# A change to a kernel

A Trainium2 kernel in Tile. Each change is traced through the code before it is run; then its result is given, and at the end why.

## The inputs

From the reference program:

~~~python
D_MODEL = 1024
BATCH = 1
SEQ = 128
DEPTH = 2
DEC_BATCH = 1
DEC_SEQ = 1024
PAST_LEN = 128
GRID_W = 64
N_ATT = (DEPTH + 1) // 2
N_CONV = DEPTH // 2
H_DIFF = 4
DH_DIFF = 64
DIFF_QK = H_DIFF * 2 * DH_DIFF
DIFF_V = H_DIFF * 2 * DH_DIFF
H_MLA = 8
Q_LORA = 256
KV_LORA = 128
QK_NOPE = 64
QK_ROPE = 32
V_MLA = 64
ATT_IN = 2 * DIFF_QK + DIFF_V + Q_LORA + KV_LORA + QK_ROPE
ATT_SPLITS = [DIFF_QK, 2 * DIFF_QK, 2 * DIFF_QK + DIFF_V, 2 * DIFF_QK + DIFF_V + Q_LORA,
              2 * DIFF_QK + DIFF_V + Q_LORA + KV_LORA]
ATT_OUT = DIFF_V + H_MLA * V_MLA
CONV_CH = 512
CONV_WIDTH = 31
POOL_CH = 512
POOL_WINDOWS = (2, 4, 8, 16)
POOL_GROUPS = len(POOL_WINDOWS)
POOL_GC = POOL_CH // POOL_GROUPS
CONV_IN = 2 * CONV_CH + POOL_CH
CONV_OUT = CONV_CH + POOL_CH
D_FF = 4 * D_MODEL
ROPE_BASE = 10000.0
Q_BLOCK = 128
NORM_EPS = 1e-5
DEEPNORM_ALPHA = (2 * DEPTH) ** 0.25
DEEPNORM_BETA = (8 * DEPTH) ** -0.25
kernel_name = 'hybrid_diffattn_mla_conformer_pool_dit'
~~~

The reference program's inputs, by name, type and shape:

~~~text
x_prompt: float32 [1, 128, 1024]
x_sample: float32 [1, 1024, 1024]
cache_diff_k: float32 [1, 1, 128, 4, 128]
cache_diff_v: float32 [1, 1, 128, 4, 128]
cache_mla_ckv: float32 [1, 1, 128, 128]
cache_mla_krope: float32 [1, 1, 128, 32]
c: float32 [1, 1024]
c_ctx: float32 [1024]
w_ada: float32 [2, 1024, 6144]
b_ada: float32 [2, 6144]
ln_mix_g: float32 [2, 1024]
ln_mix_b: float32 [2, 1024]
ln_mlp_g: float32 [2, 1024]
ln_mlp_b: float32 [2, 1024]
w_mlp_in: float32 [2, 1024, 4096]
w_mlp_out: float32 [2, 4096, 1024]
w_att_in: float32 [1, 1024, 1952]
w_uq: float32 [1, 256, 768]
w_ukv: float32 [1, 128, 1024]
q_norm_g: float32 [1, 256]
kv_norm_g: float32 [1, 128]
lam_q1: float32 [1, 64]
lam_k1: float32 [1, 64]
lam_q2: float32 [1, 64]
lam_k2: float32 [1, 64]
diff_norm_g: float32 [1, 128]
w_att_out: float32 [1, 1024, 1024]
w_conv_in: float32 [1, 1024, 1536]
conv_w: float32 [1, 31, 512]
conv_b: float32 [1, 512]
conv_norm_g: float32 [1, 512]
conv_norm_b: float32 [1, 512]
w_pool: float32 [1, 4, 128, 128]
pool_scale: float32 [1, 512]
w_conv_out: float32 [1, 1024, 1024]
~~~

## The kernel

This version passes the check below. Parts that the changes do not touch are left out, as marked.

~~~python
import math
from contextlib import ExitStack, contextmanager
import numpy as np
import concourse.bass as bass
import concourse.tile as tile
from concourse import mybir
from concourse.masks import make_identity
from concourse._compat import with_exitstack
F32 = mybir.dt.float32
F32R = mybir.dt.float32r
AF = mybir.ActivationFunctionType
ALU = mybir.AluOpType
# ... lines 13 to 28 left out
CW = 31
PADL = 15
POOLW = (2, 4, 8, 16)
def rope_table():
# ... lines 33 to 38 left out
    for half in (16, 8):
        r, c = ang(row, half).astype(np.float64), ang(col, half).astype(np.float64)
        outs.append(np.concatenate([np.cos(r), np.cos(r), np.cos(c), np.cos(c)], 1))
        outs.append(np.concatenate([-np.sin(r), np.sin(r), -np.sin(c), np.sin(c)], 1))
    return np.concatenate(outs, 1).astype(np.float32)
def pool_table():
    out = np.zeros((4, 4, 8), np.float32)
    for g, w in enumerate(POOLW):
        for e, (n, t0) in enumerate(((SEQ_S, 0), (SEQ_S, SEQ_S - 8), (P, 0), (P, P - 8))):
            t = np.arange(t0, t0 + 8)
            lo = np.maximum(t - w // 2, 0)
# ... lines 50 to 56 stand in the diff
    PE, ACT, DVE, POOL, SP = nc.tensor, nc.scalar, nc.vector, nc.gpsimd, nc.sync
    ST = {"a": ACT, "p": POOL, "s": SP}[CFG["st"]]
    LD = {"a": ACT, "p": POOL, "s": SP}[CFG["ld"]]
    dbg = dbg or {}
    def hi(eng, out, src):
        if eng == "a":
            ACT.copy(out, src)
        elif eng == "p":
            POOL.tensor_scalar(out, src, 1.0, 0.0, op0=ALU.mult, op1=ALU.add)
        else:
            DVE.tensor_copy(out, src)
    def lo(eng, out, src, h):
# ... lines 69 to 76 left out
    class Pipe:
        def __init__(self):
            self.gens = []
        def add(self, g, skip=0):
            if next(g, self) is not self:
                self.gens.append([g, skip])
        def step(self):
            left = []
            for it in self.gens:
# ... lines 86 to 89 left out
                left.append(it)
# ... lines 91 to 94 left out
    def run_all(g):
        for _ in g:
            pass
    class Order:
# ... lines 99 to 101 left out
        def __init__(self, bufs, rings={}):
# ... lines 103 to 110 left out
        def has(self, op):
            for b in op["take"]:
                if b in self.free:
                    if self.free[b] < op["take"].count(b):
                        return False
                else:
                    _, r, ids, _ = self.slots(b)
# ... lines 118 to 120 left out
        def take(self, op):
            for b in op["take"]:
# ... lines 123 to 135 left out
        def add(self, eng, ns, fn, deps=(), take=(), give=(), prio=None):
            op = dict(eng=eng, ns=ns, fn=fn, need=[d for d in deps if d is not None], take=take, give=give,
                      prio=(len(self.ops) if prio is None else prio, len(self.ops)), end=None)
            self.ops.append(op)
            return op
        def ready(self, op):
# ... lines 142 to 144 left out
        def emit(self, spare=None):
            todo = {}
            for op in sorted(self.ops, key=lambda p: p["prio"]):
                todo.setdefault(op["eng"], []).append(op)
            until = {e: 0 for e in todo}
            now, done, left = 0, [], len(self.ops)
            while left:
# ... lines 152 to 156 left out
                for e, ops in todo.items():
                    if until[e] > now:
                        later.append(until[e])
                        continue
                    for op in ops[: self.AHEAD]:
                        at = self.ready(op)
                        if at is None:
                            continue
                        if at > now:
                            later.append(at)
                            continue
                        if any(b in short for b in op["take"]) or not self.has(op):
                            short.update(op["take"])
# ... lines 170 to 177 left out
                    self.take(op)
                    op["end"] = until[e] = now + op["ns"]
                    done.append(op)
                    later.append(op["end"])
                    op["fn"]()
                if spare:
                    later.append(now + 100)
# ... lines 185 to 193 left out
    big = ctx.enter_context(tc.tile_pool(name="big", bufs=6))
    rawp = ctx.enter_context(tc.tile_pool(name="rawp", bufs=2))
    def raw_tile(name):
        return rawp.tile([P, 1024], F32, tag="raw", name=name)
    def phase(es, side):
        def mk(nm, b, **k):
            if "space" not in k:
                k["side"] = side
            return es.enter_context(tc.tile_pool(name=nm, bufs=b, reuse_waits="tile", **k))
        return mk
    wcount = [0]
    def load_w(src, pool, mid=None, engs=("a", "v"), name="w", keep=None, kept=None):
        n = wcount[0]
        wcount[0] += 1
        raw = raw_tile(f"raw{n}")
# ... lines 209 to 211 left out
        hi(engs[0], w[:, 0], raw)
        if kept is not None:
            SP.dma_start(out=w[:, 1].bitcast(F32), in_=kept)
        else:
            lo(engs[1], w[:, 1], raw, w[:, 0])
# ... lines 217 to 281 left out
        DVE.tensor_tensor(out=lpr, in0=lq[:, 0::2, :], in1=lq[:, 1::2, :], op=ALU.mult)
        ls = sp.tile([P, 2], F32, name="ls")
        DVE.tensor_reduce(out=ls, in_=lpr, axis=AX.X, op=ALU.add)
        le = sp.tile([P, 2], F32, name="le")
        ACT.activation(le, ls, AF.Exp)
        DVE.tensor_tensor(out=lam, in0=le[:, 0:1], in1=le[:, 1:2], op=ALU.subtract)
        DVE.tensor_scalar(lam, lam, float(LAM_INIT), None, op0=ALU.add)
# ... lines 289 to 292 left out
    def ada(l, s, h, sp, psm, pst, engs, raws=None, rb=3, ab_=1, between=None):
        c0 = s * D + h * 512
        def raw_half(name):
            return raws.tile([P, 1024], F32, tag="raw", bufs=rb, name=name) if raws else raw_tile(name)
# ... lines 297 to 302 left out
        for k2 in range(4):
# ... lines 304 to 308 left out
            for _ in range(CFG["bt"]) if between else ():
# ... lines 310 to 332 left out
        for c in range(2) if off_pe else ():
            parts = raw_half(f"ap{l}{s}{h}{c}").rearrange("p (i n) -> p i n", i=2).bitcast(F32R)
            hi("a", parts[:, 0], acc[:, c])
            lo(CFG["qe"][2], parts[:, 1], acc[:, c], parts[:, 0])
            for i in range(2):
                PE.matmul(ps[:2, :], pick[:, c, :], parts[:, i], start=c == 0 and i == 0 and not on_pe, stop=c == 1 and i == 1)
        am = sp.tile([P, 512], F32, tag="am", bufs=ab_, name=f"am{l}{s}{h}")[:2]
        hi(CFG["qe"][3], am, ps[:2, :])
# ... lines 341 to 348 left out
        DVE.tensor_tensor(out=mt[:, :, 4 * h : 4 * h + 4], in0=pt[:, :8].rearrange("p (k c) -> p c k", k=4), in1=b, op=ALU.add)
# ... lines 350 to 355 left out
    ab = {}
    def make_ab(key, l, s_sh, s_sc, ln):
        A = const.tile([P, 2, KD], F32, name=f"A{key}")
        B = const.tile([P, 2, KD], F32, name=f"B{key}")
        DVE.tensor_scalar(A, mods[l, s_sc], 1.0, None, op0=ALU.add)
# ... lines 361 to 368 left out
        ab[key] = (A, B)
    def make_xm(key, n, src, tmp, pst, engs=("p", "v"), xb=3):
        A, B = ab[key]
        xh = big.tile([P, KD, 384], F32R, tag="big", name=f"xh_{key}{n}")
        xl = big.tile([P, KD, 384], F32R, tag="big", name=f"xl_{key}{n}")
        segs = [(0, 384, 0)] if n < 2 else [(0, 256, 0), (256, 384, 1)]
        for k in range(KD):
# ... lines 376 to 378 left out
            t = tmp.tile([P, 384], F32, tag="xt", bufs=xb, name=f"xm_{key}{n}{k}")
            for s0, s1, c in segs:
                ACT.activation(t[:, s0:s1], ps[:, s0:s1], AF.Identity, scale=A[:, c, k : k + 1], bias=B[:, c, k : k + 1])
            hi(engs[0], xh[:, k, :], t)
            lo(engs[1], xl[:, k, :], t, xh[:, k, :])
# ... lines 384 to 388 left out
        st = sp.tile([P, 2, 6], F32, tag="bst", name=f"bst{i}")
# ... lines 390 to 431 left out
        DVE.tensor_tensor(out=t1, in0=src, in1=cos, op=ALU.mult)
# ... lines 433 to 439 left out
    def load_section(wpl, c0, n, raws=None, engs=("a", "v")):
        out = []
        for k2 in range(4):
            i = wcount[0]
            wcount[0] += 1
            raw = raws.tile([P, 1024], F32, tag="raw", bufs=8, name=f"raw{i}") if raws else raw_tile(f"raw{i}")
            rv = raw.rearrange("p (m n) -> p m n", m=2)[:, :, :n]
            SP.dma_start(out=rv, in_=a["w_att_in"][0][k2 * 256 : (k2 + 1) * 256, c0 : c0 + n].rearrange("(m p) n -> p m n", p=P))
            for m in range(2):
                w = wpl.tile([P, 2, 512], F32R, tag="w", name=f"wa{i}{m}")
                hi(engs[0], w[:, 0, :n], rv[:, m])
                lo(engs[1], w[:, 1, :n], rv[:, m], w[:, 0, :n])
                out.append(w)
        return out
    def att_in_phase(x, es, wpl, ws):
        with es:
# ... lines 456 to 460 left out
            late = phase(first, "left")("ai_late", 1)
# ... lines 462 to 471 left out
            wuq = late.tile([P, 2, 2, 768], F32R, name="wuq")
            for k in range(2):
                raw = tmp.tile([P, 1024], F32, tag="qs", name=f"rawuq{k}")
                SP.dma_start(out=raw[:, :768], in_=a["w_uq"][0, k * P : (k + 1) * P, :])
                hi("a", wuq[:, 0, k, :], raw[:, :768])
                lo("v", wuq[:, 1, k, :], raw[:, :768], wuq[:, 0, k, :])
            wkv = late.tile([P, 2, 2, 512], F32R, name="wkv")
# ... lines 479 to 491 left out
            def mla_v(t, slot):
                c0 = {**{i: i * P for i in range(NS)}, "ctx": SEQ_S, "prompt": TOK}[slot]
                ps = psu.tile([P, 512], F32, tag="mm", name=f"mv{slot}")
                mm3(ps, [ckvT[:, i, c0 : c0 + P] for i in range(2)], [wkv[:, i, 1, :] for i in range(2)], True, True)
                if slot == "prompt":
                    vmp = tmp.tile([P, 512], F32, tag="stg", bufs=CFG["stg"], name="vmp")
# ... lines 498 to 511 left out
            ck = tmp.tile([P, 512], F32, tag="stg", bufs=CFG["stg"], name="ck")
            SP.dma_start(out=ck, in_=a["cache_diff_k"][0, 0].rearrange("t h d -> t (h d)"))
            cv = tmp.tile([P, 512], F32, tag="stg", bufs=CFG["stg"], name="cv")
# ... lines 515 to 521 left out
            kc = tmp.tile([P, 512], F32, tag="stg", bufs=CFG["stg"], name="kc")
# ... lines 523 to 537 left out
            kpp = late.tile([P, P], F32, name="kpp")
            def project(ws, t, n, name):
                ps = (psu if name == "sec_q" and t % 2 else psm).tile([P, 512], F32, tag="mm", name=f"{name}{t}")
# ... lines 541 to 543 left out
            def sec_a(t, ps):
# ... lines 545 to 590 left out
                for hf in range(2):
                    pq = psu.tile([P, 512], F32, tag="mm", name=f"uq{t}{hf}")
                    for k in range(2):
                        mm3(pq[:, :384], [cq[:, i, k * P : (k + 1) * P] for i in range(2)],
                            [wuq[:, i, k, hf * 384 : (hf + 1) * 384] for i in range(2)], k == 0, k == 1)
                    ACT.activation(qs[:, hf * 4 : hf * 4 + 4, 0:96], pq[:, :384].rearrange("p (h e) -> p h e", h=4), AF.Copy, scale=-(96 ** -0.5))
# ... lines 597 to 602 left out
                for hf in range(2):
                    pq = pst.tile([P, 512], F32, tag="t", name=f"qmt{t}{hf}")
# ... lines 605 to 612 left out
                        st = tmp.tile([P, 512], F32, tag="stg", bufs=CFG["stg"], name=f"qmp{hf}")
# ... lines 614 to 634 left out
                    so = tmp.tile([P, 4, P], F32, tag="stg", bufs=CFG["stg"], name=f"{nm}o{t}{g}")
# ... lines 636 to 651 left out
                    kp = tmp.tile([P, 512], F32, tag="stg", bufs=CFG["stg"], name="kprm")
# ... lines 653 to 660 left out
                so = tmp.tile([P, 512], F32, tag="stg", bufs=CFG["stg"], name=f"pro{slot}")
                DVE.tensor_copy(so, pt)
                ST.dma_start(out=pd_d[:, slot, :], in_=so)
            def sec_v(t, ps):
# ... lines 665 to 668 left out
                else:
                    vp = tmp.tile([P, 512], F32, tag="stg", bufs=CFG["stg"], name="vprm")
# ... lines 671 to 674 left out
            def sec_q(t, ps):
                qv = qx.tile([P, 512], F32, tag="qraw", name=f"qraw{t}")
                ACT.activation(qv, ps, AF.Copy, scale=-0.125)
                if t < NS:
                    rq = tmp.tile([P, 8, 64], F32, tag="rop", name=f"rq{t}")
# ... lines 680 to 696 left out
                    ps = psu.tile([P, 512], F32, tag="mm", name=f"mk{pair}{n}")
# ... lines 698 to 702 left out
                ps = psu.tile([P, 512], F32, tag="mm", name=f"mkp{pair}")
# ... lines 704 to 712 left out
            qx = pool("ai_qx", CFG["qx"])
# ... lines 714 to 723 left out
    def attention_phase():
        ot = [[big.tile([P, KD, 384], F32R, tag="big", name=f"o{part}{n}") for part in range(2)] for n in range(3)]
        with ExitStack() as es:
# ... lines 727 to 730 left out
            vp = pool("at_v", 2)
# ... lines 732 to 736 left out
            def o_parts(k, rows, tok0, n, eh, el, f32src):
                done = 0
                while done < n:
                    c, off = divmod(tok0 + done, 384)
                    m = min(n - done, 384 - off)
                    oh, ol = ot[c][0][rows, k, off : off + m], ot[c][1][rows, k, off : off + m]
# ... lines 743 to 837 left out
            class PromptDiff(Prompt):
# ... lines 839 to 849 left out
                def plan(self, od, pr, after):
# ... lines 851 to 854 left out
                    def out():
                        self.ou = ep.tile([P, TOK], F32, tag="e", name="pdou")[:, :512]
                        DVE.tensor_copy(self.ou, self.po)
                    def parts(f):
                        for h in range(HD):
                            o_parts(h, slice(0, P), SEQ_S, P, "a" if f else None, None if f else "v", self.ou[:, h * P : (h + 1) * P])
# ... lines 861 to 882 left out
                        def out(g=g):
                            self.f = sp.tile([P, 2, P], F32, tag="pmv", bufs=1, name=f"pmv{g}")
                            for j in range(2):
                                ACT.copy(self.f[64 * j : 64 * j + 64], self.po[:64].rearrange("p (a j n) -> p j a n", a=2, j=2)[:, j])
# ... lines 887 to 891 left out
            class Unit:
# ... lines 893 to 904 left out
                def plan_tr(self, od, pr, ready, av_ns):
# ... lines 906 to 916 left out
                    if self.j:
                        for g in range(3):
                            a = od.add("pe", av_ns[g], lambda g=g: self.av(g), self.pair.ends if g == 0 else [a],
                                       take=("t",) if g == 0 else (), give=("pt", "pt"), prio=pr + pri["AV"] + g)
# ... lines 921 to 942 left out
            class DiffUnit(Unit):
# ... lines 944 to 950 left out
                def plan(self, od, n):
# ... lines 952 to 960 left out
                    if self.j:
                        o = od.add("a", 330, self.out, [self.last_av], give=("t",), prio=pr + self.pri["O"])
                        self.pair.head.outs.append(o)
                        if self.pr == 3:
                            hd = self.pair.head
                            w = DiffNorm(lambda: hd.ou, SEQ_S, self.h, lambda: hd.sums).plan(od, hd.outs, pr + self.pri["N"])
                            od.add("p", 4600, lambda: o_put(self.h, slice(0, P), 0, None, SEQ_S, ("p", "p"), hd.ou), [w], prio=pr + self.pri["N"] + 205)
# ... lines 968 to 998 left out
                def out(self):
                    pr, hd = self.pr, self.pair.head
                    ACT.copy(hd.ou[:, pr * 256 : (pr + 1) * 256], self.pair.po[:, :256])
            class MlaUnit(Unit):
                pri = CFG["mpri"]
                lo_pool = CFG["mlp"]
# ... lines 1005 to 1008 left out
                def plan(self, od, n):
                    pr = 100 * n
                    sc = []
                    for c in range(3):
                        sc.append(od.add("pe", 519, lambda c=c: self.score(c), sc[-1:], take=("s",) if c == 0 else (), prio=pr + self.pri["S"] + c))
                    self.scored = sc[-1]
                    mx = od.add("v", 1350, self.maxes, sc, prio=pr + self.pri["MX"])
                    ex = od.add("a", 1420, self.exps, [mx], take=("e",), give=("s",), prio=pr + self.pri["EX"])
                    self.plan_tr(od, pr, ex, (710, 710, 710))
                    if self.j:
                        hd = self.pair.head
                        o = od.add("a", 370, self.out0, [self.last_av], prio=pr + self.pri["O"])
                        hd.outs.append(od.add("v", 430, self.out1, [o], give=("t",), prio=pr + self.pri["O"] + 1))
                        if self.pr == 3:
                            hd.norm_plan(od, pr + self.pri["N"])
# ... lines 1024 to 1050 left out
            class Head:
# ... lines 1052 to 1067 left out
                def norm_plan(self, od, pr):
                    w = od.add("v", 170, self.recips, self.outs, prio=pr)
                    w = od.add("v", 1300, self.diag, [w], take=("e",), prio=pr + 1)
                    for c in range(2):
                        b = od.add("pe", 870, lambda c=c: self.spread(c), [w], take=("t",), give=("e",) if c else (), prio=pr + 2 + c)
# ... lines 1073 to 1078 left out
            def load_head(i):
                hd = heads[i]
                hd.sums = sp.tile([P, 8], F32, tag="sums", bufs=3, name=f"sums{i}")
                if i < HD:
# ... lines 1083 to 1090 left out
                    hd.v = vp.tile([P, NK, 2, P], F32R, tag="v", name=f"v{h}")
                    SP.dma_start(out=hd.v.bitcast(F32), in_=vd_d[:, h])
                    hd.ou = raw_tile(f"ou{h}")
                else:
# ... lines 1095 to 1102 left out
                    if h % 2 == 0:
                        vt[0] = vp.tile([P, 2, NK, 2, 64], F32R, tag="v", name=f"vm{h}")
# ... lines 1105 to 1108 left out
            for i in range(HD + HM):
                for pr in range(4):
# ... lines 1111 to 1113 left out
                    pairs.append(p)
# ... lines 1115 to 1136 left out
            for prompt, n in zip((PromptDiff(), PromptMla()), CFG["pn"]):
# ... lines 1138 to 1140 left out
            with tc.manual_schedule(engines={mybir.EngineType.PE, mybir.EngineType.Activation, mybir.EngineType.DVE, mybir.EngineType.Pool}):
                od.emit()
        return ot
    def out_phase(l, ot, w_name, x_first, key, before=None):
        with ExitStack() as es:
# ... lines 1146 to 1151 left out
            def load(wpl, k):
                w[k] = load_w(a[w_name][0, k * P : (k + 1) * P, :], wpl, engs=("a", CFG["wo"][ks.index(k)]), name="wo")
            def product(t):
                pp = psm if l == 0 or t % 3 < 2 else psx
                pss = [pp.tile([P, 512], F32, tag="mm", name=f"op{l}{t}{h}") for h in range(2)]
# ... lines 1157 to 1161 left out
            if l == 0:
# ... lines 1163 to 1168 left out
                for i, k in enumerate(ks):
                    load(wp if i < 4 else wpl, k)
# ... lines 1171 to 1189 left out
            def tail(t, pss):
# ... lines 1191 to 1203 left out
                norm_tile(r, sp, f"o{l}{t}", on_act=CFG["op_act"])
                ST.dma_start(out=xres_d[t], in_=r)
                rs[t] = r
                if t % 3 == 2:
                    yield
                    x.append(make_xm(key, t // 3, rs, tmp, pst, engs=CFG["op_xm"], xb=CFG["oxb"]))
            for t in range(NT):
                pss = first[t] if t in first else product(t)
                if l == 0 and t in CFG["oa"]:
                    pipe.add(ada(0, 5, CFG["oa"].index(t), adp, (psa, "t"), (psa, "t"), CFG["ae"][3], adp), CFG["al"])
# ... lines 1214 to 1217 left out
    def mlp_phase(l, x, key, uy=None, cvs=None):
        last = l == 1
        NCH = FF // 256
        LAG = CFG["lag"] if uy else NCH
        with ExitStack() as es:
# ... lines 1223 to 1226 left out
            hp = pool("ml_h", 1)
# ... lines 1228 to 1238 left out
            for i in range(4):
                hp.tile([P, 2, 2, 384], F32R, tag=f"h{3 - i if l else i}", name=f"h{l}_{i}")
            turn = [0]
            def next_pool():
                turn[0] += 1
                return wl if turn[0] % 3 == 1 else wp
# ... lines 1245 to 1256 left out
            def m1(c, n, w):
                ht = hp.tile([P, 2, 2, 384], F32R, tag=f"h{hcount[0] % 4}", name=f"h{l}{c}{n}")
                hcount[0] += 1
                for m in range(2):
                    ps = ps1.tile([P, 512], F32, tag="mm", name=f"m1{l}{c}{n}{m}")
                    for k in range(KD):
                        wt = w[k // 4]
                        cols = slice((k % 4) * 256 + m * P, (k % 4) * 256 + (m + 1) * P)
                        mm3(ps[:, :384], [wt[:, i, cols] for i in range(2)], [x[n][i][:, k, :] for i in range(2)], k == 0, k == KD - 1)
# ... lines 1266 to 1271 left out
            RQ = CFG["rq"][l]
            def m2(c, t, hw, gs=None, quarters=None):
# ... lines 1274 to 1276 left out
                for h in range(2):
                    hs = slice(h * 512, (h + 1) * 512)
                    ps = ps2.tile([P, 512], F32, tag="mm", name=f"m2{l}{c}{t}{h}")
# ... lines 1280 to 1292 left out
            for n in range(3):
                with prio(CFG["m1_prio"][n]):
# ... lines 1295 to 1319 left out
            def finish(t, lt):
                dst = (o["y_sample"][0, t * P : (t + 1) * P, :] if t < NS else o["y_prompt"][0]) if last else xres_d[t]
                if last and t in CFG["fin_v"]:
# ... lines 1323 to 1330 left out
                if last:
                    (POOL if t < CFG["fin_pool"] else DVE).tensor_tensor(out=y[t], in0=y[t], in1=lt[:, 0, :], op=ALU.mult)
                    POOL.tensor_tensor(out=y[t], in0=y[t], in1=lt[:, 1, :], op=ALU.add)
                ST.dma_start(out=dst, in_=y[t])
            adas = [(*ls, h) for ls in (((1, 5),) if last else ((1, 0), (1, 1), (1, 2), (1, 3), (1, 4))) for h in range(2)]
# ... lines 1336 to 1344 left out
            for c in range(NCH - 1):
                if adas:
                    pipe.add(ada(*adas.pop(0), adp, (pst, "t"), (pst, "t"), CFG["ae"][2]))
                elif c == RQ and not last:
# ... lines 1349 to 1360 left out
                if end:
                    w2n = load2(c + 1)
                    if last:
                        tl = big.tile([P, 3, D], F32, tag="big", name="tail")
# ... lines 1365 to 1370 left out
                for n in range(3 if c < LAG else 2):
# ... lines 1372 to 1376 left out
                    if end:
                        hw.append((hts.pop((c + 1, n)), w2n))
                    if end and n == 2:
                        prompt_residual(xr8)
                    for t in CFG["eo"] if end and n == 2 else range(3 * n, 3 * n + 3):
# ... lines 1382 to 1386 left out
                    if end:
# ... lines 1388 to 1391 left out
                        if gp is None and not uy:
                            gp = hp.tile([P, 1536], F32, tag=f"h{3 * (c + 1) % 4}", name="gp")[:, :D]
                            load_bc(gp, gate_d[l, 5][1])
                        if not last:
                            x_next.append(make_xm(key, n, y, tmp, pst, engs=CFG["xm_engs"] if n < 2 else CFG["xm_last"]))
# ... lines 1397 to 1401 left out
            for c in range(LAG, NCH, 2):
# ... lines 1403 to 1406 left out
                for _ in range(CFG["ci"][(c - LAG) // 2]):
# ... lines 1408 to 1420 left out
                if end:
                    gp = hp.tile([P, 1536], F32, tag=f"h{hcount[0] % 4}", name="gp")[:, :D]
                    load_bc(gp, gate_d[l, 5][1])
                    prompt_residual(load_xr8())
                for t in CFG["eo"] if end else range(6, NT):
# ... lines 1426 to 1428 left out
            x_next.append(make_xm(key, 2, y, tmp, pst, engs=CFG["xm_last"]))
# ... lines 1430 to 1437 left out
    def conv_begin(cvs, i, x, w, psp, tmp, uy):
# ... lines 1439 to 1442 left out
        for n in range(2):
            pss = []
            for e in range(2):
                ps = psp.tile([P, 512], F32, tag="mm", name=f"ci{i}{n}{e}")
                for k in range(KD):
                    mm3(ps[:, :384], [w[e][:, h, k * P : (k + 1) * P] for h in range(2)], [x[n][h][:, k, :] for h in range(2)], k == 0, k == KD - 1)
                pss.append(ps)
                if e == 0:
                    sg = tmp.tile([P, 384], F32, tag="xt", bufs=3, name=f"csg{i}{n}")
                    ACT.activation(sg, ps[:, :384], AF.Sigmoid)
            for c0, m, d0 in pieces(n, PADL):
                DVE.tensor_tensor(out=u[:, d0 : d0 + m], in0=pss[1][:, c0 : c0 + m], in1=sg[:, c0 : c0 + m], op=ALU.mult)
        with prio(CFG["tapp"]):
            for j in range(CFG["tt"][i]):
# ... lines 1457 to 1464 left out
    def conv_phase(x, cvs, uyes):
# ... lines 1466 to 1472 left out
        if CFG["cvo"]:
            cp = pool("cv_c", 2)
        if not CFG["cvo"]:
# ... lines 1476 to 1485 left out
        Order.CHAIN = CFG["chain"]
        od = Order({}, {"raw": 2, "w": 4, "mm": 4, "sg": 3, "tap": 3, "cn": 3, "k": 2, "wdg": 2, "l": 2})
        def load(src, mid, lo_eng, pri, name):
            box = {}
            def dma():
                box["raw"] = raw = raw_tile(f"raw{name}")
                SP.dma_start(out=raw.rearrange("p (m n) -> p m n", m=mid), in_=src)
                box["w"] = wp.tile([P, 2, 1024], F32R, tag="w", name=name)
            w = d = box["op"] = od.add("sp", 2500, dma, take=("raw", "w"), prio=pri)
            w = od.add("a", 1050, lambda: hi("a", box["w"][:, 0], box["raw"]), [w], prio=pri)
            w = od.add(lo_eng, 1130 if lo_eng == "v" else 2300, lambda: lo(lo_eng, box["w"][:, 1], box["raw"], box["w"][:, 0]), [w], give=(("raw", d),), prio=pri)
            return box, w
        def proj(box, n, nm, ready, pri, give=()):
            def fn():
                box[nm, n] = ps = psm.tile([P, 512], F32, tag="mm", name=f"cv{nm}{n}")
# ... lines 1501 to 1510 stand in the diff
            for n in (2,):
                g = proj(bg, n, f"g{i}", [rg, ra], pri, (("w", bg["op"]),) if n == 2 else ())
                q = proj(ba, n, f"a{i}", [rg, ra], pri, (("w", ba["op"]),) if n == 2 else ())
                box = {}
                def sig(n=n, box=box):
                    box["sg"] = sp.tile([P, 384], F32, tag="sg", bufs=3, name=f"sg{i}{n}")
                    ACT.activation(box["sg"], bg[f"g{i}", n][:, :384], AF.Sigmoid)
                def mul(n=n, box=box):
                    for c0, m, d0 in pieces(n, PADL):
                        DVE.tensor_tensor(out=cvs["u", i][:, d0 : d0 + m], in0=ba[f"a{i}", n][:, c0 : c0 + m], in1=box["sg"][:, c0 : c0 + m], op=ALU.mult)
                s = od.add("a", 500, sig, [g], take=("sg",), give=(("mm", g),), prio=pri)
                gated[i, n] = od.add("v", 480, mul, [s, q], give=(("mm", q), ("sg", s)), prio=pri)
        never = dict(end=None, eng=None)
        class Taps:
            def __init__(self, i, c0, c1, at, npe):
                self.i, self.c0, self.c1, self.m = i, c0, c1, c1 - c0
                self.need = gated.get((i, min((c1 + PADL - 1) // 384, 2)))
                self.at, self.npe, self.v, self.ends = at or npe, npe, None, []
                self.first = od.add("y", 1, lambda: None, [never])
                self.through = od.add("y", 1, lambda: None, [never])
                for n, (b0, b1) in enumerate(CH):
                    if c0 < b1 and b0 < c1:
                        done.setdefault((i, n), []).append(self.through)
            def step(self, now, last):
# ... lines 1535 to 1537 left out
                op = dict(eng="v", ns=225 + self.m * 103 // 100, need=[need] if need else [], take=(), give=(), prio=None, end=None)
                at = od.ready(op)
                if at is None or at > now and not (last and self.v):
# ... lines 1541 to 1544 left out
                op["fn"] = lambda: conv_tap(cvs, self.i, j, self.c0, self.c1, not self.npe)
# ... lines 1546 to 1552 left out
        def pe_taps(i):
            npe = CFG["npe"][i]
            for n, (c0, c1) in enumerate(PCH[i] if npe else ()):
                box = {}
                def fn(c0=c0, c1=c1, box=box, n=n):
                    box["ps"] = psk.tile([P, 512], F32, tag="k", name=f"tp{i}{n}")[:, : c1 - c0]
                    for j in range(npe):
                        PE.matmul(box["ps"], dgs[i][:, j, :], cvs["u", i][:, j + c0 : j + c1], start=j == 0, stop=j == npe - 1)
                p = od.add("pe", npe * (c1 - c0) * 168 // 100, fn, [gated[i, min((c1 + PADL - 1) // 384, 2)], diags[i]], take=("k",),
                           give=(("wdg", diags[i]),) if n == len(PCH[i]) - 1 else (), prio=CFG["ppri"][i])
                over = [u for u in units if u.i == i and u.c0 < c1 and c0 < u.c1]
                def merge(c0=c0, c1=c1, box=box):
                    acc = cvs["acc", i][:, c0:c1]
                    DVE.scalar_tensor_tensor(out=acc, in0=box["ps"], scalar=vec("conv_b", i), in1=acc, op0=ALU.add, op1=ALU.add)
                m = od.add("v", 225 + (c1 - c0) * 103 // 100, merge, [p] + [u.first for u in over], give=(("k", p),), prio=-1)
                for u in over:
                    u.ends.append(m)
        units, diags = [], {}
        def diag(i):
            npe = CFG["npe"][i]
            def fn():
                dgs[i] = sp.tile([P, max(CFG["npe"]), P], F32, tag="wdg", bufs=2, name=f"wdg{i}")
                for j in range(npe):
                    ACT.activation(dgs[i][:, j, :], ident, AF.Copy, scale=convw[:, i, j : j + 1])
            if npe:
                diags[i] = od.add("a", 280 * npe, fn, take=("wdg",), prio=500 + i)
        def spare(e, now):
            if e == "v":
                live = [u for u in units if u.at < CW][: CFG["live"]]
                for force in (False, True):
                    for u in live:
# ... lines 1584 to 1586 left out
        def pool_in(gs, pri):
            zin = {g: [] for g in gs}
            ws = {g: load(W[:, (8 + g) * P : (9 + g) * P].rearrange("(k p) n -> p k n", p=P), KD, CFG["clo"][8 + g], pri, f"wz{g}") for g in gs}
            st = {}
            for g in gs:
                def start(g=g):
                    z = zs[g] = zp.tile([P, ZL], F32, tag="z", name=f"z{g}")
                    for c0, c1 in ((0, HB), (ZP, ZP + HB), (ZL - HB, ZL)):
                        POOL.memset(z[:, c0:c1], 0.0)
                st[g] = od.add("p", 150, start, [ws[g][1]], prio=pri)
# ... lines 1597 to 1603 stand in the diff
                    zin[g].append(od.add("a", 500, out, [q, st[g]], give=(("mm", q),), prio=pri))
            for g in gs:
                windows(g, zin[g], pri + CFG["wpri"])
        def windows(g, ready, pri):
            w, box = POOLW[g], {}
            e = CFG["we"][g]
            steps = w.bit_length() - 1
            def adds():
                s, ln = zs[g], ZL
# ... lines 1613 to 1617 left out
                box["s"] = s
            t = win[g, "adds"] = od.add(e, (2620 if e == "p" else 1300) * steps, adds, ready, take=(("tap", steps),), prio=pri)
            b0 = HB - w // 2
            def mean():
                s, z = box["s"], zs[g]
                for e, c0 in enumerate((0, SEQ_S - HB, SEQ_S + HB, ZN - HB)):
                    k = b0 + c0
                    DVE.tensor_tensor(out=s[:, k : k + HB], in0=s[:, k : k + HB], in1=tabs["pcnt"][:, g, e], op=ALU.mult)
                DVE.scalar_tensor_tensor(out=z[:, HB : HB + ZN], in0=s[:, b0 : b0 + ZN], scalar=1.0 / w, in1=z[:, HB : HB + ZN],
                                         op0=ALU.mult, op1=ALU.subtract)
# ... lines 1628 to 1634 stand in the diff
            box = {}
            sc = vec("pool_scale", g)
            def fn():
                m = 384 if n < 2 else ZN - 768
                box["ps"] = psl.tile([P, 512], F32, tag="t", name=f"wp{g}{n}")
                PE.matmul(box["ps"][:, :m], wrs[g], zs[g][:, HB + n * 384 : HB + n * 384 + m], start=True, stop=True)
            def out(part):
                for c0, d0, q in [(0, 0, 384)] if n < 2 else [(0, 0, 256), (256 + HB, 256, 128)]:
                    oh, ol = [t[:, 4 + g, d0 : d0 + q] for t in parts(n)]
                    ps = box["ps"][:, c0 : c0 + q]
                    if part == 0:
                        ACT.activation(oh, ps, AF.Copy, scale=sc)
# ... lines 1647 to 1653 stand in the diff
            need = [op for i in range(4) for op in done.get((i, n), ())] + [done.get(n - 1)]
            for j in range(3):
                t = 3 * n + j
                b = {}
                def tr(t=t, b=b):
                    c0 = t * P if t < NS else SEQ_S + PADL
                    b["ps"] = ps = psk.tile([P, 512], F32, tag="k", name=f"ct{t}")
                    for i in range(4):
                        PE.transpose(ps[:, i * P : (i + 1) * P], cvs["acc", i][:, c0 : c0 + P], ident)
# ... lines 1663 to 1673 left out
                def out(t=t, j=j, b=b):
                    xn[j] = cp.tile([P, 512], F32, tag="cn", bufs=3, name=f"cn{t}")
                    ACT.activation(xn[j], b["ps"], AF.Identity, scale=b["rs"][:, :1], bias=b["rs"][:, 1:2])
                p = od.add("pe", 450, tr, need, take=("k",), prio=pri)
                w = od.add("v", 760, stats, [p], prio=pri)
                w = od.add("p", 470, root, [w], prio=pri)
                w = od.add("v", 80, shift, [w], prio=pri)
                ready.append(od.add("a", 670, out, [w], take=("cn",), give=(("k", p),), prio=pri))
            for i in range(4):
                b = {}
                def back(i=i, b=b):
                    b["ps"] = ps = psl.tile([P, 512], F32, tag="t", name=f"cb{n}{i}")
                    for j in range(3):
                        PE.transpose(ps[:, j * P : (j + 1) * P], xn[j][:, i * P : (i + 1) * P], ident)
                def silu(i=i, b=b):
# ... lines 1689 to 1697 stand in the diff
            load_bc(tabs["pcnt"], a["pcnt"])
            for g in range(4):
                wrs[g] = sp.tile([P, P], F32, tag="wpr", bufs=4, name=f"wpr{g}")
                SP.dma_start(out=wrs[g], in_=a["w_pool"][0, g])
        tabs["op"] = od.add("sp", 2000, small, prio=250)
        for n, w in enumerate(CFG["cord"]):
            if isinstance(w, int):
                conv_in(w, 100 * n)
                diag(w)
            else:
                pool_in([int(c) for c in w], 100 * n)
        units += [Taps(i, 0, UA, CFG["tt"][i], 0) for i in range(4) if CFG["tt"][i] < CW] + [Taps(i, UA, UN, 0, CFG["npe"][i]) for i in CFG["tseq"]]
        for i in range(4):
            pe_taps(i)
        for n in range(3):
            norm(n, CFG["npri"])
            for g in (int(c) for w in CFG["cord"] if isinstance(w, str) for c in w):
                pool_out(g, n, CFG["npri"])
        wo = {}
        for k in (4, 5, 6, 7):
            box, _ = load(a["w_conv_out"][0, k * P : (k + 1) * P, :], 1, CFG["wolo"], CFG["wopri"], f"wo1{k}")
            wo[k] = box
        with tc.manual_schedule(engines={getattr(mybir.EngineType, e) for e in CFG["cman"]}):
# ... lines 1721 to 1725 left out
        return [oc[n] for n in range(3)], ({k: b["w"] for k, b in wo.items()}, psl, outer, close)
    es_in = ExitStack()
    wpl = phase(es_in, "left")("ai_w", CFG["wp"])
    with ExitStack() as es:
        pool = phase(es, "right")
        xp = pool("s0x", CFG["xb"])
# ... lines 1732 to 1734 left out
        with tc.manual_schedule(engines={mybir.EngineType.SP}):
            with ExitStack() as es2:
# ... lines 1737 to 1742 left out
                for s_ in range(2):
                    for h_ in range(2):
                        run_all(ada(0, s_, h_, ap_, (psm, "mm"), (pst, "t"), CFG["ae"][0], raws, 8, between=small))
                run_all(small)
                make_ab("a0", 0, 0, 1, None)
# ... lines 1748 to 1753 left out
                x[2] = make_xm("a0", 2, xs, tmp, pst, xb=2)
                ws = load_section(wpl, 1536, 416, raws, CFG["sa"])
                load_x(0)
            x[0] = make_xm("a0", 0, xs, tmp, pst, xb=2)
            load_x(1)
            x[1] = make_xm("a0", 1, xs, tmp, pst, xb=2)
    att_in_phase(x, es_in, wpl, ws)
    ot = attention_phase()
    wp = ctx.enter_context(tc.tile_pool(name="wp", bufs=4, side="right", reuse_waits="tile"))
# ... lines 1763 to 1766 left out
    oc, before = conv_phase(x, cvs, uyes)
    with ExitStack() as es:
        if CFG["spo"]:
            es.enter_context(tc.manual_schedule(engines={mybir.EngineType.SP}))
        x = out_phase(1, oc, "w_conv_out", False, "f1", before)
# ... lines 1772 to 1778 left out
def kernel(**inputs):
# ... lines 1780 to 1798 left out
    return tuple(r.results[0][f"out_{n}"] for n, _ in _OUTS)
~~~

## The check

Each version is built for the chip and then run in the instruction-level simulator with its race detector on. The run must end, and the outputs must be finite and agree with the reference within bounds. A version can fail by a data race, a semaphore race, a deadlock, NaN or inf, wrong values, a read of memory that it has not written, or a refusal by the build. The simulator fills memory that was never written with NaN and refuses most reads of bytes that still belong to an earlier tile. Tile gives a tile its slot at its first write; tiles of one tag take their slots in the order in which the code first writes them, while other ready work may be reordered; a deadlock over slots is found when the kernel is built.

## Change 1, to the kernel above

~~~diff
--- before.py
+++ after.py
@@ -50,7 +50,7 @@
             hi = np.minimum(t + w // 2 - 1, n - 1)
             out[g, e] = w / (hi - lo + 1).astype(np.float32)
     return out
-CFG = {'fin_v': (6, 7), 'eo': (8, 6, 7), 'xm_last': ('p', 'v'), 'cvo': 0, 'spo': 0, 'wt': 0, 'wopri': 2000, 'wolo': 'v', 'mk': (2, 3, 4, 5), 'al': 1, 'ab': 2, 'hp': (0, 2, 5, 7, 10, 12), 'oa': (2, 5), 'bt': 2, 'xb': 6, 'qe': 'aapa', 'wp': 10, 'sa': ('p', 'v'), 'ae': ('vvvvtttttttttttt', 'v', 'vp', 'va'), 'pn': (46, 62), 'dpri': {'AV': 279, 'TF': -71, 'T': 79, 'CB': 324, 'O': -91, 'RC': 21, 'EX': 285, 'MX': 29, 'LO': 71, 'HI': 12, 'S': -214, 'N': -247, 'NO': 34}, 'dlp': (0, 1, 2), 'mpri': {'AV': 298, 'TF': -153, 'T': -2, 'CB': 63, 'O': 155, 'RC': -35, 'EX': 194, 'MX': 108, 'LO': 298, 'HI': -84, 'S': -403, 'N': 48, 'NO': -214}, 'mlp': (), 'qx': 2, 'a0': 1, 'stg': 3, 'wa': 4, 'st': 'a', 'ld': 's', 'sp_prio': 0, 'm1_prio': (0, 0, 0), 'rq': (10, 10), 'wo': 'vvvvvvvv', 'op_act': True, 'op_xm': ('a', 'v'), 'fin_pool': 9, 'xm_engs': ('p', 'v'), 'lo': 'ppp', 'nd': (21, 21, 20, 16), 'npe': (8, 8, 8, 8), 'cord': ('32', 0, 1, 2, 3, '10'), 'tpri': 1000, 'npri': 0, 'wpri': 0, 'cpri': 0, 'we': 'pppp', 'oxb': 2, 'tseq': (0, 1, 2, 3), 'lag': 6, 'ci': (2, 1, 1, 0, 0), 'tt': (31, 31, 31, 31), 'tapp': 40, 'live': 4, 'pq': 2, 'sth': 6, 'chain': 60, 'ohi': 'a', 'ppri': (110, 210, 310, 410), 'late': 25000, 'clo': 'vvvvvvvvvvvv', 'cman': ('Activation', 'DVE', 'Pool'), 'tch': (((0, 369), (369, 1167)), ((0, 1167),), ((0, 1167),), ((0, 384), (384, 768), (768, 1167)))}
+CFG = {'fin_v': (6, 7), 'eo': (8, 6, 7), 'xm_last': ('p', 'v'), 'cvo': 0, 'spo': 0, 'wt': 0, 'wopri': 2000, 'wolo': 'v', 'mk': (2, 3, 4, 5), 'al': 1, 'ab': 2, 'hp': (0, 2, 5, 7, 10, 12), 'oa': (2, 5), 'bt': 2, 'xb': 6, 'qe': 'aapa', 'wp': 10, 'sa': ('p', 'v'), 'ae': ('vvvvtttttttttttt', 'v', 'vp', 'va'), 'pn': (46, 62), 'dpri': {'AV': 279, 'TF': -71, 'T': 79, 'CB': 324, 'O': -91, 'RC': 21, 'EX': 285, 'MX': 29, 'LO': 71, 'HI': 12, 'S': -214, 'N': -247, 'NO': 34}, 'dlp': (0, 1, 2), 'mpri': {'AV': 298, 'TF': -153, 'T': -2, 'CB': 63, 'O': 155, 'RC': -35, 'EX': 194, 'MX': 108, 'LO': 298, 'HI': -84, 'S': -403, 'N': 48, 'NO': -214}, 'mlp': (), 'qx': 2, 'a0': 1, 'stg': 3, 'wa': 4, 'st': 'a', 'ld': 's', 'sp_prio': 0, 'm1_prio': (0, 0, 0), 'rq': (10, 10), 'wo': 'vvvvvvvv', 'op_act': True, 'op_xm': ('a', 'v'), 'fin_pool': 9, 'xm_engs': ('p', 'v'), 'lo': 'ppp', 'nd': (21, 21, 20, 16), 'npe': (8, 8, 8, 8), 'cord': ('32', '10', 0, 1, 2, 3), 'tpri': 1000, 'npri': 0, 'wpri': 0, 'cpri': 0, 'we': 'pppp', 'oxb': 2, 'tseq': (0, 1, 2, 3), 'lag': 6, 'ci': (2, 1, 1, 0, 0), 'tt': (31, 31, 31, 31), 'tapp': 40, 'live': 4, 'pq': 2, 'sth': 6, 'chain': 60, 'ohi': 'a', 'ppri': (110, 210, 310, 410), 'late': 25000, 'clo': 'vvvvvvvvvvvv', 'cman': ('Activation', 'DVE', 'Pool'), 'tch': (((0, 369), (369, 1167)), ((0, 1167),), ((0, 1167),), ((0, 384), (384, 768), (768, 1167)))}
 @with_exitstack
 def trunk(ctx: ExitStack, tc: tile.TileContext, a: dict, o: dict, dbg=None):
     nc = tc.nc
@@ -1501,10 +1501,12 @@
                 w = box["w"]
                 for k in range(KD):
                     mm3(ps[:, :384], [w[:, i, k * P : (k + 1) * P] for i in range(2)], [x[n][i][:, k, :] for i in range(2)], k == 0, k == KD - 1)
-            return od.add("pe", 3850, fn, ready + late[n], take=("mm",), give=give, prio=pri)
+            q = od.add("pe", 3850, fn, ready + late[n], take=("mm",), give=give, prio=pri)
+            last[n].append(q)
+            return q
         late = [[], [], [od.add("x", CFG["late"], lambda: None)]]
         dgs, zs, gated, wrs, win, done, tabs = {}, {}, {}, {}, {}, {}, {}
-        last = [None] * 3
+        last = [[] for _ in range(3)]
         def conv_in(i, pri):
             (bg, rg), (ba, ra) = [load(W[:, c * P : (c + 1) * P].rearrange("(k p) n -> p k n", p=P), KD, CFG["clo"][2 * i + e], pri, f"wc{c}")
                                   for e, c in enumerate((4 + i, i))]
@@ -1597,7 +1599,7 @@
             for n in range(3):
                 for g in gs:
                     box, r = ws[g]
-                    last[n] = q = proj(box, n, f"z{g}", [r], pri, (("w", box["op"]),) if n == 2 else ())
+                    q = proj(box, n, f"z{g}", [r], pri, (("w", box["op"]),) if n == 2 else ())
                     def out(g=g, n=n, box=box):
                         for c0, m, d0 in pieces(n, HB):
                             ACT.copy(zs[g][:, d0 : d0 + m], box[f"z{g}", n][:, c0 : c0 + m])
@@ -1628,7 +1630,7 @@
             win[g] = od.add("v", 1700, mean, [t, tabs["op"]], give=(("tap", t),), prio=pri)
         oc = {}
         def parts(n):
-            if n not in oc:
+            for n in range(len(oc), n + 1):
                 oc[n] = [big.tile([P, KD, 384], F32R, tag="big", name=f"oc{part}{n}") for part in range(2)]
             return oc[n]
         def pool_out(g, n, pri):
@@ -1647,7 +1649,7 @@
                     else:
                         DVE.scalar_tensor_tensor(out=ol, in0=ps, scalar=sc, in1=oh.bitcast(F32), op0=ALU.mult, op1=ALU.subtract)
             t = od.add("pe", 700, fn, [win[g], tabs["op"]], take=("l",), prio=pri)
-            w = od.add("a", 500, lambda: out(0), [t, last[n]], prio=pri)
+            w = od.add("a", 500, lambda: out(0), [t, *last[n]], prio=pri)
             od.add("v", 530, lambda: out(1), [w], give=(("l", t),), prio=pri)
         def norm(n, pri):
             xn, ready = {}, []
@@ -1689,9 +1691,9 @@
                     b["t"] = sp.tile([P, 384], F32, tag="sg", bufs=3, name=f"cs{n}{i}")
                     ACT.activation(b["t"], b["ps"][:, :384], AF.Silu, scale=vec("conv_norm_g", i), bias=vec("conv_norm_b", i))
                 p = done[n] = od.add("pe", 340, back, ready, take=("l",), give=[("cn", r) for r in ready] if i == 3 else (), prio=pri)
-                s = od.add("a", 560, silu, [p, last[n]], take=("sg",), give=(("l", p),), prio=pri)
+                s = od.add("a", 560, silu, [p, *last[n]], take=("sg",), give=(("l", p),), prio=pri)
                 oh = CFG["ohi"]
-                w = od.add(oh, 560, lambda i=i, b=b: hi(oh, parts(n)[0][:, i, :], b["t"]), [s, last[n]], prio=pri)
+                w = od.add(oh, 560, lambda i=i, b=b: hi(oh, parts(n)[0][:, i, :], b["t"]), [s], prio=pri)
                 od.add("v", 470, lambda i=i, b=b: lo("v", parts(n)[1][:, i, :], b["t"], parts(n)[0][:, i, :]), [w], give=(("sg", s),), prio=pri)
         def small():
             tabs["pcnt"] = sp.tile([P, 4, 4, HB], F32, tag="pcnt", bufs=1, name="pcnt")
~~~

### Trace

1. Hunks in order.
 - `CFG['cord']`: `('32', 0, 1, 2, 3, '10')` becomes `('32', '10', 0, 1, 2, 3)`. Pool groups 1 and 0 move from priority 500 to 100. `conv_in(i)` moves from 100+100i to 200+100i.
 - `proj`: the op is appended to `last[n]` and returned.
 - `last`: three lists instead of three `None`.
 - `pool_in`: no longer assigns `last[n]`.
 - `parts(n)`: makes every missing `oc` pair up to n (tag `big`).
 - `pool_out`, `silu`: depend on `*last[n]`.
 - `hi` into `parts(n)[0]`: depends on `[s]` only.

2. Names. `proj` reads `last` and `late` as closure variables of `conv_phase`. Both are bound before the `cord` loop makes the first `conv_in` or `pool_in` call. `step(self, now, last)` has its own parameter, and `last = l == 1` lives in `mlp_phase`. `od.add` takes any iterable: `need=[d for d in deps if d is not None]`, so `[t, *last[n]]` is legal. In `pool_in`, `q` is still bound before `[q, st[g]]` uses it. No unbound name turns up in the printed lines.

3. Is `last[n]` complete when it is unpacked? `norm` and `pool_out` are called in `for n in range(3)` after the whole `cord` loop. By then `last[0]` and `last[1]` hold 4 z projections each. `last[2]` holds 4 z projections and 2 x 4 from `conv_in`, whose loop is `for n in (2,)`, so 12. Nothing is appended later, because the `wo` loads call only `load`.

4. What did the old scalar protect? `big` has `bufs=6`, and x[0..2], hi and lo, fill the six slots. The first write of `oc` parts n needs a pair released. Formerly the last assignment came from group 0 at priority 500, behind the convolutions. With the new order a scalar would have named a group 0 projection at priority 100, while `conv_in` projections reading x[2] come later. An ACT write to `oc` emitted before those readers would stall ACT, which is in `cman`, ahead of the `hi` and `sig` ops that those projections need. The list closes this: for n = 2 all 12 readers have ended in the model, and so have been emitted, before `out(0)` or `silu` is.

5. Other readers of x[0] and x[1]: `conv_begin` runs `for n in range(2)` earlier, taking `x` and `uy` from the MLP side. Its full placement is left out, but its loop does not change. Inside `conv_phase` only the z projections read x[0] and x[1].

6. Slot count by trips. The first `oc` writes for n=0 follow `last[0]`: x[0]'s two slots have their readers emitted, and two tiles are wanted. Middle, n=1: four slots and four tiles. Last, n=2: six and six. Could chunk 1 be written first and land in x[0]'s slots? Within a group, n=0 and n=1 have equal needs and n=0 sorts first, so group 0's n=0 precedes its n=1; `last[0]` is then already emitted when `last[1]` ends. The n=2 projections wait for the `late` op at 25000. Any of these slots therefore waits only on emitted instructions.

7. `parts`: with `oc` empty and n=1, `range(0, 2)` is evaluated first; the loop makes 0 and 1 and leaves n at 1, so `return oc[n]` is right. With n already present, `range(len(oc), n + 1)` is empty and n is untouched. Tiles made early but unwritten hold no slot, since a slot is given at the first write. Six tiles are made in all.

8. `hi` without `last[n]`: its one dependency `s` is `silu`, which has it. `lo` follows `w`. For `pool_out`, `lo` follows `out(0)`. Order is kept.

9. Could the emitter run dry? Rings: `"w": 4, "raw": 2, "mm": 4`. Loads of 3, 2, 1, 0 take all four w. Each is given back by its n=2 projection once `late` ends, whereas formerly two of the four were conv 0's, which waited on `late` too. Conv loads then take w two at a time. Raw is freed by `lo`, mm by `out` or by `sig` and `mul`. None of these needs `l`.

10. Two `pool_out`s for n=2 may hold both `l` slots while their `out` waits for `last[2]`. The conv projections need w, raw, mm and sg only. `silu` takes sg only when it runs, after its dependencies, and `lo` gives it back. So `last[2]` does not loop back through `l`. Taps come after `gated`, and so does `norm` for n=1 and n=2, and `back` obtains `l` once those outputs run.

11. Priorities: `ppri` 110 to 410 now precedes `conv_in` at 200 to 500, so `pe_taps(i)` sorts before the projections feeding it. It waits on `gated[...]` and is skipped in `for op in ops[: self.AHEAD]`. PE has 9 `tr`, 12 `back` and 12 `pool_out` ops at priority 0 ahead as well. Formerly group '10' at 500 stood behind those plus all four conv groups' taps, and now conv 3 does. The value of `AHEAD` is left out, and so is the fallback. On ACT, diag 0 ties with conv 3 at 500 but needs only `wdg`.

12. `tabs["op"]` at 250 now sits behind conv 0's loads instead of conv 0's and conv 1's, so it is no later in the list. The `windows` means still list it. Group order in `windows` and `pool_out` stays 3, 2, 1, 0, so the `tap` take order can remain as before.

13. `zs` tiles for 1 and 0 are started earlier, and `zp`'s size is in lines left out. No ring in `Order` counts z, although every other reused tag there is counted; the printed lines show no fault.

14. Values: the same projections, windows, taps and weights are computed, only in another order. DVE's 8 PE taps and its own taps are chosen by `npe` and `CW`, both unchanged. No operand changes engine or memory.

15. Weighing: the riskiest access is the first ACT write into `oc` chunk 2, on slots that `conv_in` projections still read. `last[n].append(q)` with `[t, *last[n]]` and `[p, *last[n]]` closes it. What remains is the unseen look-ahead and z pool depth. The forecast is that the version will pass.

Verdict before the run: it passes the check (chance of passing: 84 in 100).

### Result

The version passed the check. It also gave the right result on a Trainium2 chip.

## Why change 1 passed

A near version deadlocked:

~~~text
DeadlockException: Deadlock detected!
Tile oc02_18701 (needed by I-18703, InstActivation from kernel.py::1646) is waiting for a slot of tag 'big' of pool 'big' (bufs=6); all of that tag's slots are held by oc00_18557, oc01_18649, oc10_18558, oc11_18650, xh_a12_18082, xl_a12_18083.
Tile rawwc2_18790 (needed by I-18791, InstDMACopy from kernel.py::1492) is waiting for a slot of tag 'raw' of pool 'rawp' (bufs=2); all of that tag's slots are held by rawwc1_18696, rawwc6_18745.
If the tiles on a line above must be live at the same time, raise bufs= for their tag or give some of them another tag.
  line 1796, in kernel: with _tile.TileContext(nc, schedule_with_timeline_sim=True) as tc:
~~~

From that version to this one (the hunks that bear on the fault; one other is left out):

~~~diff
--- before.py
+++ after.py
@@ -1502,8 +1502,10 @@
                 for k in range(KD):
                     mm3(ps[:, :384], [w[:, i, k * P : (k + 1) * P] for i in range(2)], [x[n][i][:, k, :] for i in range(2)], k == 0, k == KD - 1)
-            return od.add("pe", 3850, fn, ready + late[n], take=("mm",), give=give, prio=pri)
+            q = od.add("pe", 3850, fn, ready + late[n], take=("mm",), give=give, prio=pri)
+            last[n].append(q)
+            return q
         late = [[], [], [od.add("x", CFG["late"], lambda: None)]]
         dgs, zs, gated, wrs, win, done, tabs = {}, {}, {}, {}, {}, {}, {}
-        last = [None] * 3
+        last = [[] for _ in range(3)]
         def conv_in(i, pri):
             (bg, rg), (ba, ra) = [load(W[:, c * P : (c + 1) * P].rearrange("(k p) n -> p k n", p=P), KD, CFG["clo"][2 * i + e], pri, f"wc{c}")
@@ -1598,5 +1600,5 @@
                 for g in gs:
                     box, r = ws[g]
-                    last[n] = q = proj(box, n, f"z{g}", [r], pri, (("w", box["op"]),) if n == 2 else ())
+                    q = proj(box, n, f"z{g}", [r], pri, (("w", box["op"]),) if n == 2 else ())
                     def out(g=g, n=n, box=box):
                         for c0, m, d0 in pieces(n, HB):
@@ -1648,5 +1650,5 @@
                         DVE.scalar_tensor_tensor(out=ol, in0=ps, scalar=sc, in1=oh.bitcast(F32), op0=ALU.mult, op1=ALU.subtract)
             t = od.add("pe", 700, fn, [win[g], tabs["op"]], take=("l",), prio=pri)
-            w = od.add("a", 500, lambda: out(0), [t, last[n]], prio=pri)
+            w = od.add("a", 500, lambda: out(0), [t, *last[n]], prio=pri)
             od.add("v", 530, lambda: out(1), [w], give=(("l", t),), prio=pri)
         def norm(n, pri):
@@ -1690,7 +1692,7 @@
                     ACT.activation(b["t"], b["ps"][:, :384], AF.Silu, scale=vec("conv_norm_g", i), bias=vec("conv_norm_b", i))
                 p = done[n] = od.add("pe", 340, back, ready, take=("l",), give=[("cn", r) for r in ready] if i == 3 else (), prio=pri)
-                s = od.add("a", 560, silu, [p, last[n]], take=("sg",), give=(("l", p),), prio=pri)
+                s = od.add("a", 560, silu, [p, *last[n]], take=("sg",), give=(("l", p),), prio=pri)
                 oh = CFG["ohi"]
-                w = od.add(oh, 560, lambda i=i, b=b: hi(oh, parts(n)[0][:, i, :], b["t"]), [s, last[n]], prio=pri)
+                w = od.add(oh, 560, lambda i=i, b=b: hi(oh, parts(n)[0][:, i, :], b["t"]), [s], prio=pri)
                 od.add("v", 470, lambda i=i, b=b: lo("v", parts(n)[1][:, i, :], b["t"], parts(n)[0][:, i, :]), [w], give=(("sg", s),), prio=pri)
         def small():
~~~

`Order` counts rings for `raw`, `w`, `mm` and others, but not for `big`. Only dependencies keep an `oc` write from being emitted ahead of the reads that must free its slot.

With the new `cord`, group 0's projections sit at priority 100 and the `conv_in` projections of x[2] at 200 to 500. In the near version `last[n] = q = proj(...)` kept only the last pool projection, so `out(0)` for n=2 could be emitted before the convolutions had read x[2].

Its message shows this. The activation I-18703 needs `oc02`; the six `big` slots are held by the four `oc` tiles of n=0 and n=1 and by `xh_a12` and `xl_a12`, which are x[2]. `rawwc2` waits behind `rawwc1` and `rawwc6`. Likely the ACT `hi` that would help free those raws stands behind I-18703 on ACT, whose order `cman` fixes; without `wc2` x[2] keeps a reader.

Here `last[n].append(q)`, with `[t, *last[n]]` and `[p, *last[n]]`, makes both ACT paths to the first write wait for all 12 projections reading x[2]. `hi` keeps that through `s`. The rule, that under a fixed engine order a slot given at first write must not wait on a reader that itself needs work emitted behind that write on the same engine, comes from the message and the code. The `parts` hunk likely only fixes the tile creation order.

The trace in hindsight. Step 4 decided it: it names the stall on x[2]'s slots and the list that prevents it, as the near run's message shows. Its 12 recounts: 4 z plus 2 x 4.

Step 13 is false: "every other reused tag there is counted". `big` is reused by the `oc` tiles and is absent from the nine rings, which is why `last[n]` must guard it.

Step 14's "DVE's 8 PE taps" is false: `PE.matmul` does them, `npe` being 8 per channel group.

Step 12 leaves out the '10' loads: six loads precede `small` before and after, so its "no later" holds.

Steps 11 and 13 rested on the left-out `AHEAD` and z pool; the pass settles both doubts for this setting.

To carry over. When a hand-made emission order is rearranged, check each tile whose tag the emitter does not count: on an engine whose order is fixed, its first write must not be emitted ahead of work on that engine that a reader of the tile whose slot it takes still needs; here the dependency on all the readers, not only on the one reader that a variable happened to keep, ensures that.
